# A change to a kernel

A Trainium2 kernel in raw Bass. Each change is traced through the code before it is run; then its result is given, and at the end why.

## The inputs

From the reference program:

~~~python
D_MODEL = 1024
BATCH = 1
SEQ = 512
DEPTH = 2
GRID_W = 64
CTX_LEN = 256
Q_BLOCK = 128
EPS = 1e-6
ROPE_BASE = 10000.0
H_A = 8
Q_LORA = 384
KV_LORA = 256
NOPE_A = 64
ROPE_A = 32
V_A = 64
H_B = 4
DH_B = 64
V_B = 2 * DH_B
D_FF = 2816
CONV_W = 3
QKV_B = H_B * 2 * DH_B
IN_W = Q_LORA + KV_LORA + ROPE_A + 3 * QKV_B + 2 * D_MODEL
A_HEADS = 8
HEAD_DIM = 64
A_WIDTH = A_HEADS * HEAD_DIM
IDX_HEADS = 4
IDX_DIM = 64
TOPK_MAX = 256
ATTN_SCALE = HEAD_DIM ** -0.5
IDX_SCALE = (IDX_DIM ** -0.5) * (IDX_HEADS ** -0.5)
ROPE_THETA = 500000.0
ROT_DIM = HEAD_DIM // 4
B_HEADS = 4
B_DK = 32
B_DV = 64
B_KWIDTH = B_HEADS * B_DK
B_VWIDTH = B_HEADS * B_DV
GATE_RANK = 16
GATE_TAU = 16.0
CHUNK = 64
POOL_WINDOWS = (2, 4, 8, 16)
C_GROUPS = 4
C_GROUP_DIM = 64
C_WIDTH = C_GROUPS * C_GROUP_DIM
MIX_WIDTH = A_WIDTH + B_VWIDTH + C_WIDTH
IN_WIDTH = sum(SPLIT_SIZES)
CONV_WIDTH = 3
_drawn_inputs = setup_inputs
def setup_inputs(seed=0):
    out = dict(first_inputs(seed))
    for name, value in second_inputs(seed + 1).items():
        if name != "x":
            out[name + "_2"] = value
    return out
def setup_inputs(seed=0):
    import zlib
    import numpy as np
    out = dict(_drawn_inputs(seed))
    spreads = {}
    factors = {'g_mix': 5.568,
     'g_ffn': 3.047,
     'g_q': 8.0,
     'g_kv': 8.0,
     'lam_q1': 4.593,
     'lam_k1': 4.801,
     'lam_q2': 4.577,
     'lam_k2': 5.167,
     'g_sub': 4.843,
     'conv_b': 4.653,
     'b_gate_2': 8.0,
     'gla_norm_g_2': 5.886,
     'norm2_g_2': 2.749,
     'conv_b_2': 6.677,
     'final_norm_g_2': 2.842}
    for name, (base, spread) in spreads.items():
        noise = np.random.default_rng([zlib.crc32(name.encode()), seed]).standard_normal(out[name].shape)
        drawn = base * np.exp(spread * noise) if base else spread * noise
        out[name] = __import__('jax').numpy.asarray(drawn.astype(out[name].dtype))
    for name, factor in factors.items():
        out[name] = (out[name] * factor).astype(out[name].dtype)
    return out
~~~

## The kernel

This version passes the check below. Parts that the changes do not touch are left out, as marked.

~~~python
import math
import numpy as np
import concourse.bass as bass
import concourse.mybir as mybir
from concourse.alu_op_type import AluOpType as ALU
P = 128
D = 1024
DC = D // P
CTX, SEQ = 256, 512
TOK = CTX + SEQ
LAYERS = 2
EPS = 1e-6
H_A, NOPE, ROPE_A, V_A = 8, 64, 32, 64
QK_A = NOPE + ROPE_A
Q_LORA, KV_LORA = 384, 256
H_B, DH_B = 4, 64
F = 2816
FC = F // P
GRID_W = 64
ROPE_BASE = 10000.0
MODS = 6 * DC
# ... lines 22 to 29 left out
PAD = max(POOL_WINDOWS)
HALVES = (256, 128, 64, 32, 16)
QT = SEQ // P
NORM_BANK = 7
TILE_COLS = P
SLAB_TILES = 8
SLAB = SLAB_TILES * TILE_COLS
RAW_SLOTS, SPLIT_SLOTS = 2, 2
ACC_BANKS = 4
NEG = -1e30
TAKEN = -3e38
BANK = 512
# ... lines 42 to 61 left out
COLS, NCOLS = param_columns()
LORA_SLABS, UP_A_SLABS = 6, H_A * QK_A // P // 2 + 1 + 1
MIX_SLABS = LORA_SLABS + H_B + UP_A_SLABS + H_B + 4 + 3 * DC
OUT_SLABS = DC
FFN_SLABS = 2 * FC + 3 * DC
HALF = FC // 2
BOTH_DOWN = HALF * DC // SLAB_TILES
BOTH_SLABS = 2 * (2 * HALF + BOTH_DOWN)
APART = CTX + 2
WIDE = APART + SEQ
# ... lines 72 to 75 left out
ADA_GROUPS = ([(0, m) for m in range(2 * DC)], [(0, m) for m in range(2 * DC, MODS)],
              [(1, m) for m in range(2 * DC, MODS)], [(1, m) for m in range(2 * DC)])
ADA_VECTORS = (2, 2, 1, 2)
ADA_SLOTS = (16, 2, 2, 4)
ADA_AFTER = {**{n: 2 for n in range(2, 8)}, 8: 1, 9: 1, **{n: 2 for n in range(10, 15)}, 21: 5, 22: 3}
DOWN_AT = [MIX_SLABS + OUT_SLABS + 2 * HALF + half * (2 * HALF + BOTH_DOWN) for half in range(2)]
# ... lines 82 to 84 left out
    return sum(len(range(slot, len(tiles), slots)) for tiles, slots in zip(ADA_GROUPS[:group], ADA_SLOTS) if slot < slots)
# ... lines 86 to 88 left out
    def add(self, k=1):
        self.n += k
        return self
    def now(self, back=0, times=1):
        v = (self.n - back) * times
        return v if self.i is None else self.i * (self.per * times) + v
# ... lines 95 to 99 left out
class Loop:
    def __init__(self, eng, turns, *counts):
        self.fori, self.turns, self.counts = eng.Fori(0, turns), turns, counts
    def __enter__(self):
        i = self.fori.__enter__()
        for c, per in self.counts:
            c.enter(i, per)
        return i
    def __exit__(self, *e):
        self.fori.__exit__(*e)
        for c, _ in self.counts:
            c.leave(self.turns)
def groups_of(l):
    return [(0, CTX), (CTX, SEQ)] if l == 0 else [(CTX, SEQ)]
BOTH = [(0, CTX), (CTX, SEQ)]
LAT = [(CTX, SEQ)]
def roped(tiles):
    events, pending = [], None
    for name, groups, rope in tiles:
# ... lines 119 to 128 left out
    G = groups_of(l)
    events = [e for m in range(3) for e in tile_of(("cq", m), G)]
    events += [e for m in range(2) for e in tile_of(("ckv", m), BOTH)] + tile_of(("kr", 0), BOTH)
    events += [("norm", "squares", None)] + tile_of(("dq", 0), G) + [("rot", ("kr", 0), None)] + tile_of(("dq", 1), G)
    events += [("norm", "sums", None), ("rot", ("dq", 0), None)] + tile_of(("dq", 2), G)
    events += [("norm", "spread", None), ("rot", ("dq", 1), None)] + tile_of(("dq", 3), G) + [("rot", ("dq", 2), None)]
# ... lines 135 to 138 left out
    G = groups_of(l)
    after = {("qr", 0): ("dq", 3), ("qr", 1): ("qr", 0), ("qn", 0): ("qr", 1)}
# ... lines 141 to 150 left out
    steps = steps_of(l)
# ... lines 152 to 193 left out
MIX_ORDER = (6, 7, 0, 1, 2, 3, 4, 5)
IN2_AT = [LAYERS * (MIX_SLABS + OUT_SLABS) + BOTH_SLABS + FFN_SLABS + l * (IN2_SLABS + OUT_SLABS + FFN_SLABS)
          for l in range(LAYERS)]
POOL_SLABS = [range(n + 5, n + 20) for n in IN2_AT]
# ... lines 198 to 203 stand in the diff
    ctx = ExitStack()
    with ctx:
# ... lines 206 to 219 left out
        mod = sb("mod", [P, LAYERS, MODS, 2])
        gain = sb("gain", [P, 2, DC, 2])
# ... lines 222 to 230 left out
        KB = 1024
        def ph(name, kb, shape, dt=F32):
            return sb(name, shape, dt, at=PH + int(kb * KB))
        FW = 48 + -(-2 * HALF * WIDE * 4 // 32) * 32 / KB
# ... lines 235 to 241 left out
        h_hl = ph("h_hl", 0, [P, 2, DC, TOK], F32R)
        M = 48
        SEQS = (TOK, SEQ)
# ... lines 245 to 267 left out
        def chunks(name, l, places):
# ... lines 269 to 274 left out
        unB = [[ph(f"unB{l}{i}", a + w * i, [P, SEQS[l]]) for i in range(2)] for l, a, w in ((0, 60, 3), (1, 131, 2))]
        gate_b = [[ph(f"gate_b{l}{i}", a + w * i, [P, SEQS[l]]) for i in range(2)] for l, a, w in ((0, 138, 3), (1, 135, 2))]
# ... lines 277 to 283 stand in the diff
        h2 = ph("h2", 0, [P, 2, DC, SEQ], F32R)
        g_hl = ph("g_hl", 32, [P, 2, FC, SEQ], F32R)
        FT = 32 + 2 * FC * 2
# ... lines 287 to 291 left out
        h2w = ph("h2w", 0, [P, 2, DC, TOK], F32R)
        gw_hl = ph("gw_hl", 48, [P, 2, HALF, WIDE], F32R)
# ... lines 294 to 300 stand in the diff
        qi = ph("qi", 56, [P, 2, SEQ])
# ... lines 302 to 310 left out
        sumR = [ph(f"sumR{i}", FT + 14.5 + 2 * i, [P, SEQ]) for i in range(2)]
# ... lines 312 to 340 left out
        ps = ctx.enter_context(nc.psum_tensor("ps", [P, 8, BANK], F32))
        def col(name, j=0, w=1, rows=slice(0, P)):
            a, _ = COLS[name]
            return par[rows, a + j:a + j + w]
        def banks(b, n):
            return ps[:, b:b + 2, :].rearrange("p b n -> p (b n)")[:, 0:n]
        def sem(name):
            return ctx.enter_context(nc.semaphore(name))
# ... lines 349 to 352 left out
        slab_used = sem("slab_used")
        acc_ready = sem("acc_ready")
# ... lines 355 to 361 left out
        acc_taken = sem("acc_taken")
        sq_ready = sem("sq_ready")
        sq_summed = sem("sq_summed")
# ... lines 365 to 374 left out
        x_loaded = sem("x_loaded")
        x_ready = sem("x_ready")
# ... lines 377 to 402 left out
        pool_ready = sem("pool_ready")
# ... lines 404 to 409 stand in the diff
        gl_scaled = sem("gl_scaled")
# ... lines 411 to 416 left out
        def _(sp):
# ... lines 418 to 472 left out
        def _(pe):
            slab, res, sq, hl = Count(), Count(), Count(), Count()
            items, outs, norms, added = Count(), Count(), Count(), Count()
            def open_slab():
                slab.add()
                pe.wait_ge(split_done, slab.now())
                return split[:, (slab.n - 1) % SPLIT_SLOTS]
            owner = {}
            def open_acc(n, bank=None):
                res.add()
                if bank is not None:
                    if bank in owner:
                        pe.wait_ge(acc_taken, owner[bank])
                    owner[bank] = res.n
                    return ps[:, bank, 0:n]
                if res.n > ACC_BANKS or res.i is not None:
                    pe.wait_ge(acc_taken, res.now(back=ACC_BANKS))
                return ps[:, (res.n - 1) % ACC_BANKS, 0:n]
            def product(o, w, t, a, first, last):
                wh, wl = (w[:, j, t * P:(t + 1) * P] for j in range(2))
# ... lines 493 to 506 stand in the diff
                nc.tensor.matmul(o, col(perm, 0, P), src, start=True, stop=True).then_inc(acc_ready, 1)
            def norm(segs, sums, heads=1):
                tiles = norm_sums(segs, sums, heads)
                norm_spread(0, tiles, heads)
# ... lines 511 to 530 left out
            def norm_spread(first, count, heads=1, signal=rstd_spread):
                pe.wait_ge(rstd_ready, norms.now())
                for t in range(count):
                    j = first + t
                    for h in range(heads):
                        n = P // heads
                        mm = nc.tensor.matmul(ps[h * n:(h + 1) * n, ACC_BANKS + t // QT, (t % QT) * P:(t % QT + 1) * P],
                                              rstd[:, j * heads + h:j * heads + h + 1].to_broadcast([P, n]),
                                              col("ident", 0, P), start=True, stop=True)
                mm.then_inc(signal, 1)
            def wait_hl(n):
                hl.add(n)
                pe.wait_ge(hl_ready, hl.now())
# ... lines 544 to 547 left out
            def lambdas():
                pe.wait_ge(loaded, 32)
                pe.wait_ge(v_lam, LAYERS)
# ... lines 551 to 568 stand in the diff
                    names = [events[0][1], next(n for _, n, _ in events if n != events[0][1])]
                    first = [[g for kind, n, g in events if kind == "gemm" and n == name] for name in names]
# ... lines 571 to 574 left out
                for kind, name, g in events:
                    if kind == "gemm":
                        t0, K, opens, closes, last = weight(name)
# ... lines 578 to 593 left out
                    elif kind == "gate":
# ... lines 595 to 597 left out
                        nc.tensor.matmul(o, col(f"w_gate{layer}", 0, P, r), wi_rows[r, :], start=True, stop=True,
                                         tile_position=(GATE_ROW, 0)).then_inc(acc_ready, 1)
                    else:
                        rotate(perm(name), src(name), at["kgw" if name == "ki" else name])
            def ropes_of(l):
                tiles = {"kr": lambda m: kr[l][:, CTX:TOK], "qr": lambda m: qr[l][:, m, SEQS[l] - SEQ:],
                         "dq": lambda m: dq[l][:, m, SEQS[l] - SEQ:], "dk": lambda m: dk[l][:, m, CTX:TOK]}
# ... lines 605 to 611 stand in the diff
                    if what == "sums":
                        placed["tiles"] = norm_sums([(3, own_tokens(l, G)), (2, BOTH)], sumL[l])
                    elif what == "spread":
                        norm_spread(0, placed["tiles"])
                def act(name):
                    if name[0] in ("qr", "qn"):
                        return from_first(cq_hl[l], l)
                    return cols(ckv_hl[l] if name[0] == "kn" else h_hl)
# ... lines 620 to 653 left out
            def from_first(t, l):
                def of(k, g):
                    c = g[0] - (TOK - SEQS[l])
                    return t[:, 0, k, c:c + g[1]], t[:, 1, k, c:c + g[1]]
                return of
# ... lines 659 to 794 left out
            def mixed(l):
# ... lines 796 to 799 left out
                def gate():
                    w = open_slab()
                    for g in G:
                        gemm(w, 0, DC, cols(h_hl), g, g == G[-1])
# ... lines 804 to 823 left out
                for _ in range(2, DC):
                    gate()
# ... lines 826 to 845 stand in the diff
                    w, o = open_slab(), open_acc(SEQ)
                    for k in range(DC):
                        if n == 0 and k == 0:
                            wait_hl(DC - 1)
# ... lines 850 to 858 stand in the diff
                    mm.then_inc(slab_used, 1)
            def ffn(n, raised=False):
                if raised:
# ... lines 862 to 890 stand in the diff
# ... lines 891 to 893 left out
# ... lines 894 to 903 stand in the diff
                            for o, g in zip(os, BOTH):
                                mm = product(o, w, t % SLAB_TILES, wide(k, g), k == 0, k == HALF - 1)
# ... lines 906 to 912 stand in the diff
                    gemm(w, 0, DC, cols(h2w), g, g == BOTH[-1])
            def in2(l):
                src = {"qa": qa, "ka": ka, "qi": qi}
# ... lines 916 to 919 left out
                first = res.n
# ... lines 921 to 1033 left out
            def mixed2(l):
# ... lines 1035 to 1041 stand in the diff
                if l == 0:
# ... lines 1043 to 1050 left out
            for l in range(LAYERS):
                in2(l)
                gla(l)
# ... lines 1054 to 1067 stand in the diff
                res.add()
                if closes:
                    slab.add()
                    act.wait_ge(slab_used, slab.now())
                else:
                    acc.add()
                    act.wait_ge(acc_ready, acc.now())
                return ps[:, (res.n - 1) % ACC_BANKS if bank is None else bank, 0:n]
            def bring(dst, src, func=copy, closes=False, **kw):
                nc.scalar.activation(dst, src, func, **kw).then_inc(acc_taken, 1)
                if closes:
                    split_high()
            def split_high():
                n = cut.n
                cut.add()
                if n >= N_SLABS:
                    return
                act.wait_ge(raw_ready[n % RAW_SLOTS], n // RAW_SLOTS * 16 + 16)
                if n >= SPLIT_SLOTS:
                    act.wait_ge(slab_used, n - SPLIT_SLOTS + 1)
                nc.scalar.activation(split[:, n % SPLIT_SLOTS, 0, :], raw[:, n % RAW_SLOTS, :], copy).then_inc(hi_split, 1)
            def pass_slab():
                slab.add()
                act.wait_ge(slab_used, slab.now())
                split_high()
            def step(ins):
# ... lines 1094 to 1105 stand in the diff
                        dst = ring[squared.n % 2]
                        if squared.n > 2:
                            act.wait_ge(sq_summed, squared.now(back=2))
                    nc.scalar.activation(dst[:, c], src(k), ACT.Square).then_inc(sq_ready, 1)
            def roots(n, first=0):
                norms.add()
# ... lines 1112 to 1117 stand in the diff
                xm = x[:, m, CTX:TOK]
                if gains is not None:
                    nc.scalar.activation(h2[:, 0, m, :], xm, ACT.Identity, scale=gains(m)).then_inc(hi_ready, 1)
                for i, scale in enumerate(scales):
                    dst = sumR[i]
                    if m:
                        squared.add()
                        dst = sqR[squared.n % 2]
# ... lines 1126 to 1155 left out
            def settle(l, kind, name, g, bank=None):
# ... lines 1157 to 1164 left out
                else:
# ... lines 1166 to 1177 left out
                    else:
                        bring(d, o, closes=closes)
# ... lines 1180 to 1190 stand in the diff
                        silu_c(1)
# ... lines 1192 to 1271 left out
            def mixed(l):
# ... lines 1273 to 1280 left out
                def gate(m):
                    if m >= 2:
                        act.wait_ge(merge_done, merges.now() + m - 1)
                    nc.scalar.activation(ga[l][:, m, :], ga[l][:, m, :], ACT.Sigmoid).then_inc(gate_ready, 1)
                    for g in G:
                        bring(gate_b[l][m % 2][:, own(g)], take(g[1], g == G[-1]), ACT.Sigmoid, closes=g == G[-1])
# ... lines 1287 to 1310 left out
                for k in range(DC - 2, DC):
# ... lines 1312 to 1334 stand in the diff
                    j = m % 2
                    full.add()
                    convs.add()
                    act.wait_ge(full_ready, full.now(back=2))
# ... lines 1339 to 1363 left out
            def down(gains, scales, turns):
                if turns:
                    act.dma_start(pos[:, :], pos_in).then_inc(rope_in, 16)
                for m in range(DC):
# ... lines 1368 to 1370 left out
                    if turns and m in (4, 5):
                        angs.add()
                        act.wait_ge(ang_ready, angs.now())
                        table = (sin_t, cos_t)[m - 4]
# ... lines 1375 to 1383 stand in the diff
                    convs.add()
                    act.wait_ge(full_ready, full.now(back=2))
# ... lines 1386 to 1390 left out
                    nc.scalar.activation(saw[:, :], caw[:, :], ACT.Silu).then_inc(silu_done, 1)
# ... lines 1392 to 1398 stand in the diff
                    for m in range(DC):
# ... lines 1400 to 1407 stand in the diff
                dsts = {"qa": qa, "ka": ka, "qi": qi, "rb": rb}
# ... lines 1409 to 1411 left out
                def gemm(name):
# ... lines 1413 to 1558 left out
        def _(dve):
# ... lines 1560 to 1621 left out
            def wait_spread():
                spreads.add()
                dve.wait_ge(rstd_spread, spreads.now())
# ... lines 1625 to 1636 left out
            def norm(segs, sums, ring, un):
                inverse([seg[0:3] for seg in segs], sums, ring)
                scale_rows(segs, un)
            def scale_rows(segs, un):
                at, j, last = 0, 0, None
                for K, groups, _, src, gains, shift, dst in segs:
                    c = span(groups)
                    for k in range(K):
# ... lines 1645 to 1647 left out
                        for g in groups:
                            cg = slice(g[0], g[0] + g[1])
                            ins = nc.vector.scalar_tensor_tensor(u[:, cg], src(k, cg), gains(k, g),
                                                                 spread(ACC_BANKS, at + (g[0] - c.start) // P, g[1]),
                                                                 ALU.mult, ALU.mult)
                        ins.then_inc(full_ready, 1)
# ... lines 1654 to 1657 left out
                        last = (u[:, c], dst(k, c), shifts)
# ... lines 1659 to 1664 stand in the diff
                    nc.vector.scalar_tensor_tensor(h2[:, 1, m, :], x[:, m, CTX:TOK], gains(m), h2[:, 0, m, :].bitcast(F32),
# ... lines 1666 to 1696 left out
            def pair(t):
                return lambda k, c: (t[:, 0, k, c], t[:, 1, k, c])
            def lat_col(g):
                return slice(0, 1) if g[0] == CTX else slice(1, 2)
# ... lines 1701 to 1717 left out
            def add_bias(group):
                dve.wait_ge(ada_used, ada.now())
                (l, m), n = ADA_GROUPS[group][0], len(ADA_GROUPS[group])
                tiles = mod[:, l, m:m + n, :]
                nc.vector.tensor_tensor(tiles, tiles, col(f"b_ada{l}", m, n).unsqueeze(2).to_broadcast([P, n, 2]), ALU.add)\
                    .then_inc(mod_ready, 1)
                dve.wait_ge(mod_ready, group + 1)
# ... lines 1725 to 1743 left out
            def gains_of(l, j):
                m = DC * (1 + 3 * j)
                name = ("g_mix", "g_ffn")[j]
                v(nc.vector.scalar_tensor_tensor(gain[:, j, :, :], mod[:, l, m:m + DC, :], 1.0,
                                                 col(f"{name}{l}", 0, 2 * DC).rearrange("p (k v) -> p k v", v=2),
                                                 ALU.add, ALU.mult))
# ... lines 1750 to 1760 left out
            def turn(l, name):
# ... lines 1762 to 1770 left out
                else:
                    dst, tab = dk[l][:, m, CTX:TOK], ropeB[l]
                dve.wait_ge(acc_taken, res.now())
                rope(dst, rot[l][k % 2][:, :], tab[:, 0, :], tab[:, 1, :]).then_inc(rot_done, 1)
            def settle(l, kind, name, g):
# ... lines 1776 to 1778 left out
# ... lines 1779 to 1789 stand in the diff
                brief = [seg[0:3] for seg in segs]
# ... lines 1791 to 1864 left out
            def mixed(l):
# ... lines 1866 to 1873 left out
                def gate():
                    split_low()
                    res.add(len(G))
# ... lines 1877 to 1914 left out
# ... lines 1915 to 1932 stand in the diff
                v(nc.vector.tensor_scalar(dst[:, 0:n], u[:, 0:n], wc(0), at(b), ALU.mult, ALU.add))
# ... lines 1934 to 1942 stand in the diff
                w, b = COLS[f"conv_w{l}"][0], COLS[f"conv_b{l}"][0]
                for m in range(FC):
# ... lines 1945 to 1947 left out
                    dve.wait_ge(acc_taken, res.now())
                    conv(ca, ua[j], n, w, b, 2 * FC, m).then_inc(conv_done, 1)
                    split_low()
                    res.add()
# ... lines 1952 to 1958 stand in the diff
# ... lines 1959 to 1961 left out
            def take_scaled(dst, slab, factors):
                res.add()
# ... lines 1964 to 1977 stand in the diff
# ... lines 1978 to 1980 left out
                for m in range(FC):
# ... lines 1982 to 1985 left out
                    if m == 0:
                        copied.add()
                        dve.wait_ge(rs_ready, copied.now())
                    take_scaled(ua[j][:, 2:SEQ + 2], FFN2_AT[l] + 2 * m, rs_up[:, :])
                    conv(ca, ua[j], SEQ, w, b, FC, m).then_inc(conv_done, 1)
                    split_low()
                    take_scaled(ub[j][:, 0:SEQ], FFN2_AT[l] + 2 * m + 1, rs_up[:, :])
# ... lines 1993 to 2011 stand in the diff
                    res.add(2)
                    dve.wait_ge(acc_taken, res.now())
                    conv(caw, uaw[j], WIDE, w, b, 2 * FC, m).then_inc(conv_done, 1)
# ... lines 2015 to 2022 left out
                for half in range(2):
# ... lines 2024 to 2028 left out
                    group = 2 + half
                    free_place()
                    dve.wait_ge(c_ready, group + 1)
                    some = len(ADA_GROUPS[group]) // DC
                    for m in range(DC):
                        ada_tiles(group, m * some, some)
# ... lines 2035 to 2045 stand in the diff
# ... lines 2046 to 2224 left out
            def mixed2(l):
# ... lines 2226 to 2234 left out
                    nc.vector.tensor_tensor(mix[:, 4 + k, :], unG[k][:, :], rb[:, k, :], ALU.mult).then_inc(full_ready, 1)
# ... lines 2236 to 2242 stand in the diff
                if l == 0:
# ... lines 2244 to 2264 left out
            def split_low(n):
                pool.wait_ge(hi_split, n + 1)
                nc.gpsimd.tensor_tensor(split[:, n % SPLIT_SLOTS, 1, :], raw[:, n % RAW_SLOTS, :],
                                        split[:, n % SPLIT_SLOTS, 0, :].bitcast(F32), ALU.subtract).then_inc(split_done, 1)
# ... lines 2269 to 2401 left out
    def span(c0, n=P):
# ... lines 2403 to 2416 left out
        for half in range(2):
# ... lines 2418 to 2429 left out
        c0 = Q_LORA + KV_LORA + ROPE_A
# ... lines 2431 to 2433 left out
        parts = {"qn": np.ascontiguousarray(uq[:, :, 0:NOPE]).reshape(Q_LORA, -1),
                 "qr": np.ascontiguousarray(uq[:, :, NOPE:]).reshape(Q_LORA, -1)}
# ... lines 2436 to 2440 left out
        slab([t for j in range(H_A // 2) for t in rows(kn, span(j * P))])
# ... lines 2442 to 2448 left out
        def gate(m):
            slab(rows(w, span(c0 + D + m * P)))
# ... lines 2451 to 2467 left out
        parts = np.zeros((D, P), np.float32)
# ... lines 2469 to 2472 left out
        for c0 in (2644, 2772, 1860, 1988, 2372, 2500):
# ... lines 2474 to 2512 left out
~~~

## The check

Each version is built for the chip and then run in the instruction-level simulator with its race detector on. The run must end, and the outputs must be finite and agree with the reference within bounds. A version can fail by a data race, a semaphore race, a deadlock, NaN or inf, wrong values, a read of memory that it has not written, or a refusal by the build. The simulator fills memory that was never written with NaN and refuses most reads of bytes that still belong to an earlier tile.

## Change 1, to the kernel above

~~~diff
--- before.py
+++ after.py
@@ -198,6 +198,7 @@
 OUT2_AT = [n + IN2_SLABS for n in IN2_AT]
 FFN2_AT = [n + OUT_SLABS for n in OUT2_AT]
 DOWN1_AT = IN2_AT[0] - 3 * DC
+OUT1_AT = [MIX_SLABS, 2 * MIX_SLABS + OUT_SLABS + BOTH_SLABS]
 DOWN2_AT = [n + 2 * FC for n in FFN2_AT]
 def build(nc, wstream, ada_w, c_in, params, x_in, rope_tab, pos_in, cnt_in, out):
     from contextlib import ExitStack
@@ -277,7 +278,6 @@
         y_a, y_b = ([[ph(f"{n}{l}{i}", at[l][i], [P, SEQS[l]]) for i in range(2)] for l in range(LAYERS)]
                     for n, at in (("y_a", ((144, 51), (139, 141))), ("y_b", ((48, 54), (143, 145)))))
         m_hl = [ph(f"m_hl{l}", 0, [P, 2, DC, SEQS[l]], F32R) for l in range(LAYERS)]
-        evo = [ph(f"evo{i}", 119 + 2 * i, [P, SEQ]) for i in range(4)]
         sumN = [ph(f"sumN{i}", M + 15 * i, [P, TOK]) for i in range(2)]
         sqN = [ph(f"sqN{i}", M + 3 + 3 * i, [P, TOK]) for i in range(2)]
         unN = [ph(f"unN{i}", M + 9 + 3 * i, [P, TOK]) for i in range(2)]
@@ -294,7 +294,7 @@
         uaw, ubw = ([ph(f"{n}{i}", FW + (2 * i + j) * 3.0625, [P, WIDE + 2]) for i in range(2)]
                     for j, n in enumerate(("uaw", "ubw")))
         caw, cbw, saw = (ph(n, FW + 12.25 + 3.03125 * j, [P, WIDE]) for j, n in enumerate(("caw", "cbw", "saw")))
-        evw = [ph(f"evw{i}", FW + 12.25 + 2 * i, [P, SEQ]) for i in range(4)]
+        sumD, sqD = ph("sumD", FW + 12.25, [P, TOK]), [ph(f"sqD{i}", FW + 15.28125 + 3.03125 * i, [P, TOK]) for i in range(2)]
         qa = ph("qa", 32, [P, 4, SEQ])
         ka = ph("ka", 40, [P, 4, SEQ])
         va = ph("va", 48, [P, QT, 512])
@@ -404,6 +404,7 @@
         g_step = sem("g_step")
         stored = sem("stored")
         final_ready = sem("final_ready")
+        part_ready = sem("part_ready")
         raised_spread = sem("raised_spread")
         rs_ready = sem("rs_ready")
         tab_made = sem("tab_made")
@@ -493,14 +494,14 @@
                 nc.tensor.matmul(o, wh, a[0], start=first, stop=False)
                 nc.tensor.matmul(o, wh, a[1], start=False, stop=False)
                 return nc.tensor.matmul(o, wl, a[0], start=False, stop=last)
-            def gemm(w, t0, K, act, g, closes, bank=None):
+            def gemm(w, t0, K, act, g, closes, bank=None, signal=acc_ready):
                 o = open_acc(g[1], bank)
                 for k in range(K):
                     mm = product(o, w, t0 + k, act(k, g), k == 0, k == K - 1)
                 if closes:
                     mm.then_inc(slab_used, 1)
                 else:
-                    mm.then_inc(acc_ready, 1)
+                    mm.then_inc(signal, 1)
             def rotate(perm, src, after, bank=None):
                 pe.wait_ge(acc_taken, after)
                 o = open_acc(SEQ, bank)
@@ -551,18 +552,36 @@
                 o = open_acc(2 * LAYERS)
                 nc.tensor.matmul(o, col("ones", 0, P), lam_p[:, :, :].rearrange("p l j -> p (l j)"), start=True, stop=True)\
                     .then_inc(acc_ready, 1)
-            def first_two(groups, act, order=range(DC), before_last=None):
+            def first_two(groups, act):
                 ws = [open_slab() for _ in groups]
                 accs = [[open_acc(g[1]) for g in gs] for gs in groups]
-                for n, k in enumerate(order):
-                    if n == 6 and before_last is not None:
-                        before_last()
+                for k in range(DC):
                     wait_hl(1)
                     for w, os, gs in zip(ws, accs, groups):
                         for o, g in zip(os, gs):
-                            mm = product(o, w, k, act(k, g), n == 0, n == DC - 1)
+                            mm = product(o, w, k, act(k, g), k == 0, k == DC - 1)
+                            if k == DC - 1:
+                                mm.then_inc(slab_used if g == gs[-1] else acc_ready, 1)
+            def two_products(groups, act, order=range(DC), between=None):
+                ws, accs, early = [], [], DC - 2
+                for s in range(2):
+                    ws.append(open_slab())
+                    accs.append([open_acc(g[1]) for g in groups])
+                    for n in range(early):
+                        if s == 0:
+                            wait_hl(1)
+                        for o, g in zip(accs[s], groups):
+                            product(o, ws[s], order[n], act(order[n], g), n == 0, False)
+                if between is not None:
+                    between()
+                for s in range(2):
+                    for n in range(early, DC):
+                        if s == 0:
+                            wait_hl(1)
+                        for o, g in zip(accs[s], groups):
+                            mm = product(o, ws[s], order[n], act(order[n], g), False, n == DC - 1)
                             if n == DC - 1:
-                                mm.then_inc(slab_used if g == gs[-1] else acc_ready, 1)
+                                mm.then_inc(slab_used if g == groups[-1] else part_ready, 1)
             def project(events, weight, act, perm, src, fresh=False, norm_step=None, layer=None, at=None):
                 at, w = dict(at or {}), None
                 if fresh:
@@ -605,7 +624,10 @@
                 return (lambda name: "perm_a" if name[0] in ("kr", "qr") else "perm_b"), lambda name: tiles[name[0]](name[1])
             placed = {}
             def mla(l):
-                norm([(DC, BOTH)], sumN)
+                if l == 0:
+                    norm([(DC, BOTH)], sumN)
+                else:
+                    chunk_norm(BOTH, sumD)
                 G = groups_of(l)
                 perm, src = ropes_of(l)
                 def step(what):
@@ -826,20 +848,25 @@
                     w = open_slab()
                     branch_a(w)
                     branch_b(w)
-                first_two([G, G], from_first(m_hl[l], l))
+                two_products(G, from_first(m_hl[l], l))
                 for _ in range(2, DC):
                     w = open_slab()
                     for g in G:
-                        gemm(w, 0, DC, from_first(m_hl[l], l), g, g == G[-1])
-            def raised_sums(i, adds):
+                        gemm(w, 0, DC, from_first(m_hl[l], l), g, g == G[-1], signal=part_ready)
+            def chunk_sums(sums, tiles, adds, first=0):
                 norms.add()
                 added.add(adds)
                 pe.wait_ge(var_ready, norms.now(back=1))
                 pe.wait_ge(sq_summed, added.now())
-                for t in range(QT):
-                    mm = nc.tensor.matmul(ps[:, NORM_BANK, i * QT + t:i * QT + t + 1], sumR[i][:, t * P:(t + 1) * P],
-                                          col("ones"), start=t == 0, stop=t == QT - 1)
+                for n, t in enumerate(tiles):
+                    mm = nc.tensor.matmul(ps[:, NORM_BANK, first + n:first + n + 1], sums[:, t * P:(t + 1) * P],
+                                          col("ones"), start=n == 0, stop=n == len(tiles) - 1)
                 mm.then_inc(sums_ready, 1)
+            def chunk_norm(groups, sums, first=0):
+                tiles = [(c0 - first) // P + t for c0, n in groups for t in range(n // P)]
+                sq.add(DC * len(groups))
+                chunk_sums(sums, tiles, (DC - 1) * len(groups))
+                norm_spread(0, len(tiles))
             def raised_products(two):
                 sq.add(2 * DC if two else DC)
                 for n in range(3):
@@ -850,9 +877,9 @@
                         elif n == 0 and k == DC - 1:
                             wait_hl(1)
                         elif n == 1 and k == 1:
-                            raised_sums(0, 2 * DC - 3 if two else DC - 1)
+                            chunk_sums(sumR[0], range(QT), 2 * DC - 3 if two else DC - 1)
                         elif n == 1 and k == 4 and two:
-                            raised_sums(1, 1)
+                            chunk_sums(sumR[1], range(QT), 1, QT)
                         elif n == 2 and k == 0:
                             norm_spread(0, 2 * QT if two else QT, signal=raised_spread)
                         mm = product(o, w, k, own(h2)(k, (0, SEQ)), k == 0, k == DC - 1)
@@ -862,29 +889,34 @@
                     raised_products(False)
                     gemm(open_slab(), 0, DC, own(h2), (0, n), True)
                 else:
-                    norm([(DC, [(0, n)])], sumN)
+                    chunk_norm(LAT, sumN[0], CTX)
                     first_two([[(0, n)]] * 2, own(h2))
                     for _ in range(2):
                         gemm(open_slab(), 0, DC, own(h2), (0, n), True)
                 with Loop(pe, FC // 2 - 1, (slab, 4), (res, 4)):
                     for _ in range(4):
                         gemm(open_slab(), 0, DC, own(h2), (0, n), True)
-                wait_hl(FC)
                 act = own(g_hl)
-                with Loop(pe, 2, (slab, 12), (res, 4)):
-                    for _ in range(4):
-                        o = open_acc(n)
-                        for k in range(FC):
-                            if k % SLAB_TILES == 0:
-                                w = open_slab()
-                            mm = product(o, w, k % SLAB_TILES, act(k, (0, n)), k == 0, k == FC - 1)
-                            if k % SLAB_TILES == SLAB_TILES - 1 or k == FC - 1:
-                                mm.then_inc(slab_used, 1)
+                for m in range(DC):
+                    o = open_acc(n)
+                    for k in range(FC):
+                        if m == 0:
+                            wait_gated(k, FC)
+                        if k % SLAB_TILES == 0:
+                            w = open_slab()
+                        mm = product(o, w, k % SLAB_TILES, act(k, (0, n)), k == 0, k == FC - 1)
+                        if k % SLAB_TILES == SLAB_TILES - 1 or k == FC - 1:
+                            mm.then_inc(slab_used, 1)
+            def wait_gated(k, chunks):
+                if k == 0:
+                    wait_hl(chunks - 2)
+                elif k >= chunks - 2:
+                    wait_hl(1)
             def wide(k, g):
                 c = 0 if g[0] == 0 else APART
                 return gw_hl[:, 0, k, c:c + g[1]], gw_hl[:, 1, k, c:c + g[1]]
             def ffn_both():
-                norm([(DC, BOTH)], sumN)
+                chunk_norm(BOTH, sumN[0])
                 for half in range(2):
                     if half == 0:
                         first_two([BOTH, BOTH], cols(h2w))
@@ -894,10 +926,11 @@
                     with Loop(pe, HALF // 2, (slab, 4), (res, 8)):
                         for _ in range(4):
                             up_slab()
-                    wait_hl(HALF)
                     for m in range(DC):
                         os = [open_acc(g[1]) for g in BOTH]
                         for k in range(HALF):
+                            if m == 0:
+                                wait_gated(k, HALF)
                             t = m * HALF + k
                             if t % SLAB_TILES == 0:
                                 w = open_slab()
@@ -906,7 +939,7 @@
                                 if g == BOTH[-1] and t % SLAB_TILES == SLAB_TILES - 1:
                                     mm.then_inc(slab_used, 1)
                                 elif k == HALF - 1:
-                                    mm.then_inc(acc_ready, 1)
+                                    mm.then_inc(part_ready, 1)
             def up_slab():
                 w = open_slab()
                 for g in BOTH:
@@ -1035,7 +1068,7 @@
                 pe.wait_ge(o_taken, outs.now())
                 tiles = norm_sums([(1, [(0, SEQ)])] * 2, sumG, heads=2)
                 act = lambda k, g: (mix_hl[k][:, 0, :], mix_hl[k][:, 1, :])
-                first_two([LAT, LAT], act, MIX_ORDER, lambda: norm_spread(0, tiles, heads=2))
+                two_products(LAT, act, MIX_ORDER, lambda: norm_spread(0, tiles, heads=2))
                 for _ in range(2, DC):
                     gemm(open_slab(), 0, DC, act, (0, SEQ), True)
             for l in range(LAYERS):
@@ -1054,14 +1087,12 @@
                 dsa(l)
                 mixed2(l)
                 ffn(SEQ, raised=True)
-            sq.add(DC)
-            raised_sums(0, DC - 1)
-            norm_spread(0, QT)
+            chunk_norm(LAT, sumR[0], CTX)
         @block.scalar
         def _(act):
             res, acc, slab, sq, full = Count(), Count(), Count(), Count(), Count()
             norms, squared, rots, items, outs = (Count() for _ in range(5))
-            xs, merges, steps, idx, spreads = Count(4), Count(), Count(), Count(), Count()
+            merges, steps, idx, spreads = (Count() for _ in range(4))
             cut = Count()
             copy = ACT.Copy
             def take(n, closes, bank=None):
@@ -1094,12 +1125,10 @@
                 steps.add()
                 ins.then_inc(a_step, 1)
                 act.wait_ge(a_step, steps.now())
-            def squares(src, chunks, groups, first, ring, ready=None):
+            def squares(src, chunks, groups, first, ring):
                 act.wait_ge(acc_taken, res.now())
                 c = span(groups)
                 for k in range(chunks):
-                    if ready is not None:
-                        act.wait_ge(x_ready, ready(k))
                     dst = first
                     if k:
                         squared.add()
@@ -1112,6 +1141,16 @@
                 act.wait_ge(var_ready, norms.now())
                 r = rstd[:, first:first + n]
                 nc.scalar.activation(r, r, ACT.Sqrt).then_inc(root_ready, 1)
+            def square_part(m, g, sums, ring, first=0):
+                res.add()
+                act.wait_ge(acc_taken, res.now())
+                dst = sums
+                if m:
+                    squared.add()
+                    dst = ring[squared.n % 2]
+                    act.wait_ge(sq_summed, squared.now(back=2))
+                nc.scalar.activation(dst[:, g[0] - first:g[0] - first + g[1]], x[:, m, g[0]:g[0] + g[1]], ACT.Square)\
+                    .then_inc(sq_ready, 1)
             def raise_chunk(m, gains, scales):
                 res.add()
                 act.wait_ge(acc_taken, res.now())
@@ -1180,11 +1219,14 @@
             def mla(l):
                 G = groups_of(l)
                 first = TOK - SEQS[l]
-                act.wait_ge(x_ready, xs.now())
+                if l == 0:
+                    act.wait_ge(x_ready, 4)
+                    squares(lambda k: x[:, k, :], DC, BOTH, sumN[0], sqN)
+                roots(TOK // P)
+                if l:
+                    split_high()
                 act.dma_start(ropeA[l][:, :, :], rope_tab[:, 0:2, :]).then_inc(rope_in, 16)
                 act.dma_start(ropeB[l][:, :, :], rope_tab[:, 2:4, :]).then_inc(rope_in, 16)
-                squares(lambda k: x[:, k, :], DC, BOTH, sumN[0], sqN)
-                roots(TOK // P)
                 highs(DC, lambda k: unN[k % 2], lambda k: h_hl[:, 0, k, :], BOTH, lambda k, g: mod[:, l, k, which(g)])
                 for n, (kind, name, g) in enumerate(lora_events(l)):
                     if l == 0 and n == 2 * len(G):
@@ -1312,23 +1354,20 @@
                     merged_high(l, k)
                 merges.add(DC)
                 for m in range(DC):
+                    if m < DC - 1:
+                        pass_slab()
+                    else:
+                        slab.add()
                     for g in G:
-                        residual_term(evo, g[1], g == G[-1], mod[:, l, 2 * DC + m, which(g)])
+                        square_part(m, g, sumN[0], sqN, first)
             def merged_high(l, k):
                 act.wait_ge(merge_done, merges.now() + k + 1)
                 nc.scalar.activation(m_hl[l][:, 0, k, :], ga[l][:, k, :], copy).then_inc(hi_ready, 1)
             def which(g):
                 return slice(0, 1) if g[0] == CTX else slice(1, 2)
-            def residual_term(buf, n, closes, gate):
-                xs.add()
-                o = take(n, closes)
-                act.wait_ge(x_ready, xs.now(back=4))
-                dst = buf[(xs.n - 1) % 4][:, 0:n]
-                bring(dst, o, ACT.Identity, closes=closes, scale=gate)
             def ffn(l, n):
-                act.wait_ge(x_ready, xs.now())
-                squares(lambda k: x[:, k, CTX:TOK], DC, [(0, n)], sumN[0], sqN)
                 roots(n // P)
+                split_high()
                 highs(DC, lambda k: unN[k % 2], lambda k: h2[:, 0, k, :], [(0, n)],
                       lambda k, g: mod[:, l, 3 * DC + k, 0:1])
                 for m in range(FC):
@@ -1375,9 +1414,8 @@
                         nc.scalar.activation(table[:, :], table[:, :], ACT.Sin).then_inc(trig_ready, 1)
             angs = Count()
             def ffn_both(l):
-                act.wait_ge(x_ready, xs.now())
-                squares(lambda k: x[:, k, :], DC, BOTH, sumN[0], sqN)
                 roots(TOK // P)
+                split_high()
                 highs(DC, lambda k: unN[k % 2], lambda k: h2w[:, 0, k, :], BOTH, lambda k, g: mod[:, l, 3 * DC + k, which(g)])
                 def tile(m, j):
                     full.add()
@@ -1392,7 +1430,6 @@
                     act.wait_ge(full_ready, full.now())
                     nc.scalar.activation(gw_hl[:, 0, m, :], cbw[:, :], copy).then_inc(hi_ready, 1)
                 for half in range(2):
-                    act.wait_ge(x_ready, xs.now())
                     for m in range(HALF):
                         tile(m, m % 2)
                     silu_c(2 + half)
@@ -1400,8 +1437,15 @@
                         for t in range(m * HALF, (m + 1) * HALF):
                             if t % SLAB_TILES == SLAB_TILES - 1 and t < DC * HALF - 1:
                                 pass_slab()
-                        for g in BOTH:
-                            residual_term(evw, g[1], m == DC - 1 and g == BOTH[-1], mod[:, l, 5 * DC + m, which(g)])
+                        if half == 0:
+                            res.add(len(BOTH))
+                            if m == DC - 1:
+                                pass_slab()
+                        else:
+                            if m == DC - 1:
+                                slab.add()
+                            for g in BOTH:
+                                square_part(m, g, sumD, sqD)
             convs = Count()
             def in2(l):
                 act.dma_start(cnt[:, :, :], cnt_in).then_inc(rope_in, 16)
@@ -1659,6 +1703,19 @@
                         j += 1
                     at += (c.stop - c.start) // P
                 low(*last)
+            def add_part(m, g, sums, ring, first=0):
+                sqs.add()
+                if m:
+                    c = slice(g[0] - first, g[0] - first + g[1])
+                    added.add()
+                    dve.wait_ge(sq_ready, sqs.now())
+                    nc.vector.tensor_tensor(sums[:, c], sums[:, c], ring[added.n % 2][:, c], ALU.add).then_inc(sq_summed, 1)
+                    dve.wait_ge(sq_summed, added.now())
+            def chunk_norm(seg):
+                reciprocal_roots([seg[0:3]])
+                split_low()
+                wait_spread()
+                scale_rows([seg], unN)
             def raised_low(m, gains, sums):
                 if gains is not None:
                     dve.wait_ge(hi_ready, his.add().now())
@@ -1779,11 +1836,14 @@
                 elif closes_slab(name, g):
                     split_low()
             def mla(l):
-                gains_of(l, 0)
-                norm([(DC, BOTH, D, lambda k, c: x[:, k, c], lambda k, g: gain[:, 0, k, lat_col(g)],
-                       lambda k, g: mod[:, l, k, lat_col(g)], pair(h_hl))], sumN, sqN, unN)
+                seg = (DC, BOTH, D, lambda k, c: x[:, k, c], lambda k, g: gain[:, 0, k, lat_col(g)],
+                       lambda k, g: mod[:, l, k, lat_col(g)], pair(h_hl))
                 if l == 0:
+                    gains_of(l, 0)
+                    norm([seg], sumN, sqN, unN)
                     free_place()
+                else:
+                    chunk_norm(seg)
                 tables.add(32)
                 dve.wait_ge(rope_in, tables.now())
                 segs = lora_segments(l)
@@ -1915,18 +1975,16 @@
                 for k in range(DC - 2, DC):
                     merged_low(k)
                 merges.add(DC)
+                gains_of(l, 1)
+                if l == 0:
+                    dve.wait_ge(x_loaded, 16)
                 for m in range(DC):
-                    for j, g in enumerate(G):
-                        if g == G[-1]:
+                    for g in G:
+                        closes = g == G[-1]
+                        take_residual(m, g, mod[:, l, 2 * DC + m, lat_col(g)], OUT1_AT[l] + m if closes else None)
+                        if closes and m < DC - 1:
                             split_low()
-                        if l == 0 and m == j == 0:
-                            dve.wait_ge(x_loaded, 16)
-                        residual(evo[(m * len(G) + j) % 4], g, m)
-            def residual(buf, g, m):
-                res.add()
-                dve.wait_ge(acc_taken, res.now())
-                xm = x[:, m, g[0]:g[0] + g[1]]
-                nc.vector.tensor_tensor(xm, xm, buf[:, 0:g[1]], ALU.add).then_inc(x_ready, 1)
+                        add_part(m, g, sumN[0], sqN, TOK - SEQS[l])
             def conv(dst, u, n, w, b, taps, m):
                 at = lambda c: par[:, c + m:c + m + 1]
                 wc = lambda t: at(w + t * taps)
@@ -1934,9 +1992,8 @@
                 v(nc.vector.scalar_tensor_tensor(dst[:, 0:n], u[:, 1:n + 1], wc(1), dst[:, 0:n], ALU.mult, ALU.add))
                 return nc.vector.scalar_tensor_tensor(dst[:, 0:n], u[:, 2:n + 2], wc(2), dst[:, 0:n], ALU.mult, ALU.add)
             def ffn(l, n):
-                gains_of(l, 1)
-                norm([(DC, [(0, n)], D, lambda k, c: x[:, k, CTX:TOK], lambda k, g: gain[:, 1, k, 0:1],
-                       lambda k, g: mod[:, l, 3 * DC + k, 0:1], pair(h2))], sumN, sqN, unN)
+                chunk_norm((DC, [(0, n)], D, lambda k, c: x[:, k, CTX:TOK], lambda k, g: gain[:, 1, k, 0:1],
+                            lambda k, g: mod[:, l, 3 * DC + k, 0:1], pair(h2)))
                 v(nc.vector.tensor_tensor(gain[:, 0, :, 0], col("g_final", 0, DC), col("norm10", 0, DC), ALU.mult))
                 for t in ua + ub:
                     v(nc.vector.memset(t[:, 0:n + 2:n + 1], 0.0))
@@ -1952,7 +2009,7 @@
                     dve.wait_ge(acc_taken, res.now())
                     v(conv(cb, ub[j], n, w + FC, b + FC, 2 * FC, m))
                     gated(m, cb[:, 0:n])
-                down(DOWN1_AT, lambda m: mod[:, l, 5 * DC + m, 0:1], lambda m: gain[:, 0, m, 0:1], 2, True)
+                down(DOWN1_AT, l, lambda m: gain[:, 0, m, 0:1], 2, True)
             def gated(m, other):
                 n = SEQ
                 silus.add()
@@ -1964,14 +2021,17 @@
                 dve.wait_ge(slab_used, slab + 1)
                 nc.vector.tensor_tensor(dst, ps[:, (res.n - 1) % ACC_BANKS, :], factors, ALU.mult).then_inc(acc_taken, 1)
                 dve.wait_ge(acc_taken, res.now())
-            def take_residual(m, slab, gate):
+            def take_residual(m, g, gate, slab):
                 res.add()
-                dve.wait_ge(slab_used, slab + 1)
-                o, xm = ps[:, (res.n - 1) % ACC_BANKS, :], x[:, m, CTX:TOK]
+                if slab is None:
+                    dve.wait_ge(part_ready, parts.add().now())
+                else:
+                    dve.wait_ge(slab_used, slab + 1)
+                o, xm = ps[:, (res.n - 1) % ACC_BANKS, 0:g[1]], x[:, m, g[0]:g[0] + g[1]]
                 if gate is None:
                     ins = nc.vector.tensor_tensor(xm, xm, o, ALU.add)
                 else:
-                    ins = nc.vector.scalar_tensor_tensor(xm, o, gate(m), xm, ALU.mult, ALU.add)
+                    ins = nc.vector.scalar_tensor_tensor(xm, o, gate, xm, ALU.mult, ALU.add)
                 ins.then_inc(acc_taken, 1)
                 dve.wait_ge(acc_taken, res.now())
             def ffn2(l):
@@ -1993,19 +2053,18 @@
                     gated(m, ub[j][:, 0:SEQ])
                 last = l == LAYERS - 1
                 down(DOWN2_AT[l], None, None if last else (lambda m: col(f"norm1{l + 1}", m)), 1, not last)
-            def down(first, gate, gains, sums, turns):
+            def down(first, l, gains, sums, turns):
                 for m in range(DC):
                     split_low(2)
-                    take_residual(m, first + 3 * m + 2, gate)
+                    take_residual(m, LAT[0], None if l is None else mod[:, l, 5 * DC + m, 0:1], first + 3 * m + 2)
                     split_low()
                     raised_low(m, gains, sums)
                     if turns and m < 4:
                         (angles, reduced, sine_angles, cosine_angles)[m]()
-            copied = Count()
+            copied, parts = Count(), Count()
             def ffn_both(l):
-                gains_of(l, 1)
-                norm([(DC, BOTH, D, lambda k, c: x[:, k, c], lambda k, g: gain[:, 1, k, lat_col(g)],
-                       lambda k, g: mod[:, l, 3 * DC + k, lat_col(g)], pair(h2w))], sumN, sqN, unN)
+                chunk_norm((DC, BOTH, D, lambda k, c: x[:, k, c], lambda k, g: gain[:, 1, k, lat_col(g)],
+                            lambda k, g: mod[:, l, 3 * DC + k, lat_col(g)], pair(h2w)))
                 w, b = COLS[f"conv_w{l}"][0], COLS[f"conv_b{l}"][0]
                 def tile(m, j, chunk):
                     split_low()
@@ -2035,11 +2094,18 @@
                         for t in range(m * HALF, (m + 1) * HALF):
                             if t % SLAB_TILES == SLAB_TILES - 1 and t < DC * HALF - 1:
                                 split_low()
-                        for j, g in enumerate(BOTH):
-                            if m == DC - 1 and g == BOTH[-1]:
-                                split_low()
-                            residual(evw[2 * (m % 2) + j], g, m)
-                    add_bias(group)
+                        if m == DC - 1:
+                            add_bias(group)
+                            if half:
+                                gains_of(l + 1, 0)
+                        for g in BOTH:
+                            closes = m == DC - 1 and g == BOTH[-1]
+                            take_residual(m, g, mod[:, l, 5 * DC + m, lat_col(g)],
+                                          DOWN_AT[half] + BOTH_DOWN - 1 if closes else None)
+                            if half:
+                                add_part(m, g, sumD, sqD)
+                    if half == 0:
+                        split_low()
             lim, two_pi, big, c1 = 3.1415925, 2 * math.pi, 1.5 * 2.0 ** 23, 6.28125
             def angles():
                 a, n = cos_t[:, :], sin_t[:, :]
@@ -2236,7 +2302,7 @@
                 for k in (4, 5):
                     mix_low(k)
                 for m in range(DC):
-                    take_residual(m, OUT2_AT[l] + m, None)
+                    take_residual(m, LAT[0], None, OUT2_AT[l] + m)
                     split_low()
                     raised_low(m, lambda m: col(f"norm2{l}", m), 1)
             for l in range(LAYERS):
~~~

### Trace

1. Hunks in order.
- `OUT1_AT` added (slab indices).
- `evo` and `evw` go; `sumD` and `sqD` are added at FW+12.25 KB.
- Semaphore `part_ready` added.
- PE `gemm` takes `signal`; `first_two` is simplified; `two_products` is new.
- PE `mla(1)`, `ffn`, `ffn_both` and the tail use `chunk_norm`/`chunk_sums` (NORM_BANK columns).
- PE down products are unrolled, with `wait_gated`; down parts signal `part_ready`.
- ACT: `xs` goes, `square_part` is new, `residual_term` goes; waits on `x_ready` go from `mla(1)`, `ffn`, `ffn_both` and from the head of each half.
- DVE: `add_part` and `chunk_norm` are new; `take_residual` reads PSUM banks 0-3 directly and increments `acc_taken`; `residual` goes; `add_bias` and `gains_of` move.

2. Space and overlap. HALF = 11, WIDE = 770: 2·11·770·4 = 67760 bytes, rounded to 67776, so FW = 114.1875 KB. `sumD` starts at 126.4375 KB, on `caw`; `sqD` lies on `cbw` and `saw`, and ends at 135.5 KB, inside `saw`. They are written only in half 1's down part. Could `cbw` still be read? The PE's k = 10 product of m = 0 waits on the last gated chunk, `part_ready` follows it, and ACT's `square_part` waits on DVE's `acc_taken`. Closed.

3. `sumN[0]` at 48 KB against `y_b0` (48 and 54 KB) in `mixed(0)`. The first square waits `acc_taken` after DVE's take, which follows a product over all of `m_hl`, so every merge is over. Closed.

4. Squares and sums. With l = 0, m = 1, g0, `sqs` is 3, so both m = 0 squares are complete before DVE touches the sum. ACT picks `ring[squared.n % 2]`, DVE `ring[added.n % 2]`; each grows by 14 for BOTH and 7 for LAT. The wait `squared.now(back=2)` protects the slot. PE adds `DC * len(groups)` to `sq` and `(DC - 1) * len(groups)` to `added`. For LAT with `first` = 256 the tiles are 0..3, for BOTH 0..5. The counts close.

5. `part_ready`. In `mixed(0)` there are 8 context products: two from `two_products`, six from `gemm`. DVE passes `slab=None` eight times. In a down half the pair k = 10 and t % 8 == 7 needs 3m+2 ≡ 7 mod 8, only m = 7. So PE gives 16-1 = 15 and DVE waits 15 times, then for `DOWN_AT[half] + BOTH_DOWN`. `OUT1_AT` agrees with the order MIX, OUT, BOTH, MIX. Closed.

6. `two_products`: for G = BOTH four accumulators lie in four banks, and each has `start` once and `stop` once. Opening groups in separate banks does not clear one another's bits. `wait_hl` is called 6+2 = 8 times. `wait_gated(11)` gives 9+1+1 and `wait_gated(22)` gives 20+1+1. Both close.

7. Slab hand-over. In the out projection ACT calls `pass_slab` for m = 0..6, then `slab.add()`, and `split_high` after `roots`; DVE has seven `split_low` and the eighth in `chunk_norm`. PE opens no new slab before it has issued the sums and spread, so no cycle appears. DVE blocked in `add_part(m, g0)` waits for ACT, which waits for the whole slab of m; PE needs only the accumulator four back for g1, already taken. No deadlock.

8. `gains_of(l + 1, 0)` reads mod (1, 8..15), from group 3; `add_bias(3)` immediately precedes it. `gains_of(0, 1)` needs group 1, and (0, 16..) of that group is used by the residual at this same point. Closed as far as printed; the body of `reciprocal_roots` is left out.

9. Removed waits. The one at the head of each half in ACT's `ffn_both`, `act.wait_ge(x_ready, xs.now())`, made ACT stay behind DVE's last residual of half 0. Formerly ACT itself also emptied all down banks, so `acc_taken` increments came from one engine there. Now DVE empties them: `ins.then_inc(acc_taken, 1)`. What orders ACT's next `acc_taken` increment after DVE's?

10. Follow half 0, m = 7. Let its accumulators be R-1 and R. ACT executes `res.add(len(BOTH))`, then `pass_slab()`, which waits `slab_used`, a PE event, and splits high. No `acc_taken` wait stands here; in half 1 `square_part` has one. ACT then enters `tile(0, 0)` of half 1: `full.add()`, `convs.add()`, `act.wait_ge(full_ready, full.now(back=2))`. That count is two tiles back, tile 9 of half 0, long met. Lines 1386 to 1390 of `tile` are left out; DVE's counterpart, `res.add(2)`, `dve.wait_ge(acc_taken, res.now())`, `conv(caw, uaw[j], ...)`, shows that ACT brings the two groups with `acc_taken` increments.

11. Can PE feed that bring before DVE takes R-1? The first up slab of half 1 is stream slab 11 after the first down slab. It is split on the close of down slab 9, t = 79. For m = 7 the t loop is 77..87, so DVE does this `split_low` before `add_bias(group)`. `open_acc` for R+1 waits `acc_taken` ≥ R-3, and for R+2 ≥ R-2; DVE has reached R-2 after m = 6. `h2w` still holds its data. So PE writes R+1 and R+2 while DVE is in `add_bias`, waiting `ada_used` and `mod_ready`. ACT's `take` needs only `acc_ready`, or `slab_used` for the closing group.

12. Does ACT's own split at m = 7 hold it back until the takes? It splits down slab 10's successor by two, slab 12. Raw slot reuse needs slab 10's low part, split on the close of down slab 8 (t = 71, m = 6). Its matching `split_low` in DVE comes after the takes, but ACT's high split does not wait for that. No printed line closes the question.

13. Consequence. ACT may raise `acc_taken` to R-1 and R for accumulators R+1 and R+2 while DVE has yet to take R-1 and R. DVE's `dve.wait_ge(acc_taken, res.now())` with R-1, and PE's wait for R-1 before R+3, can then be met by either engine's increment. If ACT's arrive, PE writes R+3 into the bank of R-1 before DVE has read it: a data race follows from the same fault. Only one value in the counter was meant per accumulator.

14. The other transitions. Out projection to FFN: ACT waits `acc_taken` for every part. Half 1 to `mla(1)`: the same through `square_part`. Gates to out projection: products need all merges, hence all ACT brings. Only the half 0 to half 1 boundary is open.

15. Weighing: space, counts and slab indices hold. The fault met first is the unordered pair of increments on `acc_taken` in `ffn_both` after half 0; the PSUM overwrite depends on it and on a later slot. The forecast is a semaphore race. The remaining doubt is an ordering wait in the left-out lines of `tile`.

Verdict before the run: it fails with a semaphore race (chance of passing: 17 in 100).

### Result

The version failed with a semaphore race.

~~~text
SemaphoreRace: Activation (I-15895) increments semaphore 129:acc_taken from 212 to 213 and is not ordered after DVE (I-20906)'s wait for it >= 211, which can be met by DVE (I-20904) (incremented it to 211) and also by this update: on hardware the wait may pass after either.
~~~

## Trying a fix

Steps 9 to 13 of the trace found this fault. In the message R-1 is 211 and R is 212, DVE's last two takes in half 0; 213 is Activation's first bring in half 1. The repair must order Activation after take 212, which the removed `x_ready` wait had done.

~~~diff
--- before.py
+++ after.py
@@ -1442,4 +1442,5 @@
                             if m == DC - 1:
                                 pass_slab()
+                                act.wait_ge(acc_taken, res.now())
                         else:
                             if m == DC - 1:
~~~

Activation now waits for 212 before half 1, so its increment to 213 follows both increments that DVE's last waits count. `square_part` already orders the other new takes this way. The wait stands after `pass_slab()`, so the high split is issued first, and DVE's takes need no later printed work of Activation: no cycle shows. The risk is a second fault that this one hid, in `mla(1)` or the later norms, where lines are left out. Chance of passing: 77 in 100.

The patched version passed the check.

The run confirms the boundary between the halves as the fault, and the added wait cures it; the patched version was not run on a chip. The cause's "which the removed `x_ready` wait had done" is loose to the point of error: before the change DVE took no bank there, and that wait followed its residual adds. "Activation's first bring in half 1" rests on left-out lines of `tile`. The patch gives up one overlap: Activation's first two brings of half 1 beside DVE's last two takes.

## Why change 1 failed

An increment that a wait did not count is safe when it is ordered after the wait, or after the increments that the wait counted. The message applies this rule: ACT's increment here is ordered after neither. PE may write product 213 once `acc_taken` reaches 209 and its slab is split; DVE issues the low part of that slab after take 210 and before take 211. So ACT may bring product 213 while the counter is still 210, and ACT's increment then makes 211.

In the passing kernel ACT took both the down products and the next tile's products itself, so one engine made these increments in order.

The message shows a wait that may pass early, not a wrong value. The value 211 would also meet PE's wait before product 215, but by the printed order the bank of 211 is not overwritten: product 215 belongs to the second up slab of half 1, PE's `open_slab` first waits for `split_done` of that slab, and DVE issues its low part in the `split_low()` after the loop over `m`, behind both takes.

The trace in hindsight. The forecast of a semaphore race was right, and steps 9 to 12 decided it. Step 13 is right about the counter but false in its overwrite, and step 15 repeats it: product R+3 needs stream slab 12, whose DVE `split_low` comes after the takes of R-1 and R, as step 12 itself says, so PE neither reaches its wait for R-1 nor writes R+3 before DVE has read R-1. The run did not report that overwrite. Step 10 inferred the increments in the left-out lines of `tile` from DVE's matching waits; the message's ACT update bears that out and closes the doubt in step 15 about a hidden ordering wait.

To carry over. When the draining of PSUM banks moves from one engine to another but both still increment the same counter, check at each hand-over that the increments of the engine that takes over are ordered after the other engine's last ones, or after the waits that count those, directly or through other semaphores. A wait on the producer's semaphore does this only where the producer itself stands behind them.
